# A change to a kernel

A Trainium2 kernel in raw Bass for eight cores. Each change is traced through the code before it is run; then its result is given, and at the end why.

## The inputs

From the reference program:

~~~python
D_MODEL = 1024
BATCH = 8
SEQ = 2048
DEPTH = 2
DEC_BATCH = 128
DEC_SEQ = 8
PAST_LEN = 16384
PAGE_SIZE = 128
MIX_WIDTH = D_MODEL
POOL_WIDTH = MIX_WIDTH // 2
CONV_WIDTH = MIX_WIDTH - POOL_WIDTH
POOL_WINDOWS = (2, 4, 8, 16)
N_POOL_GROUPS = len(POOL_WINDOWS)
POOL_GC = POOL_WIDTH // N_POOL_GROUPS
POOL_BUF = max(POOL_WINDOWS) - 1
CONV_K = 3
CONV_BUF = CONV_K - 1
N_CONV_HEADS = 8
D_FF = 4 * D_MODEL
PLE_DIM = 256
IN_COLS = POOL_WIDTH + 3 * CONV_WIDTH
EPS = 1e-6
kernel_name = "hybrid_pool_shortconv_decoder_step"
def setup_inputs(seed: int = 0) -> dict:
    key = jax.random.key(seed)
    ks = jax.random.split(key, 24)
    n = lambda k, s, sc=1.0: jax.random.normal(k, s, jnp.float32) * sc
    return {
        "x_prompt": n(ks[0], (BATCH, SEQ, D_MODEL)),
        "x_sample": n(ks[1], (DEC_BATCH, DEC_SEQ, D_MODEL)),
        "state_pool": n(ks[2], (DEPTH, DEC_BATCH, POOL_BUF, POOL_WIDTH)),
        "state_conv": n(ks[3], (DEPTH, DEC_BATCH, CONV_BUF, CONV_WIDTH)),
        "p_prompt": n(ks[4], (DEPTH, BATCH, SEQ, PLE_DIM)),
        "p_sample": n(ks[5], (DEPTH, DEC_BATCH, DEC_SEQ, PLE_DIM)),
        "norm_mix": 1.0 + n(ks[6], (DEPTH, D_MODEL), 0.05),
        "w_in": n(ks[7], (DEPTH, D_MODEL, IN_COLS), D_MODEL ** -0.5),
        "pool_w": n(ks[8], (DEPTH, N_POOL_GROUPS, POOL_GC, POOL_GC), POOL_GC ** -0.5),
        "pool_scale": 1.0 + n(ks[9], (DEPTH, POOL_WIDTH), 0.1),
        "conv_w": n(ks[10], (DEPTH, CONV_K, CONV_WIDTH), CONV_K ** -0.5),
        "conv_b": n(ks[11], (DEPTH, CONV_WIDTH), 0.02),
        "w_out": n(ks[12], (DEPTH, MIX_WIDTH, D_MODEL), MIX_WIDTH ** -0.5),
        "norm_mlp": 1.0 + n(ks[13], (DEPTH, D_MODEL), 0.05),
        "w_up": n(ks[14], (DEPTH, D_MODEL, D_FF), D_MODEL ** -0.5),
        "w_down": n(ks[15], (DEPTH, D_FF, D_MODEL), D_FF ** -0.5),
        "norm_ple": 1.0 + n(ks[16], (DEPTH, D_MODEL), 0.05),
        "w_ple_gate": n(ks[17], (DEPTH, D_MODEL, D_MODEL), D_MODEL ** -0.5),
        "w_ple_proj": n(ks[18], (DEPTH, PLE_DIM, D_MODEL), PLE_DIM ** -0.5),
        "norm_f": 1.0 + n(ks[19], (D_MODEL,), 0.05),
    }
~~~

## The kernel

This version passes the check below. Parts that the changes do not touch are left out, as marked.

~~~python
import numpy as np
from contextlib import ExitStack
import concourse.bass as bass
import concourse.mybir as mybir
from concourse.bass_utils import run_bass_kernel_spmd
F32 = mybir.dt.float32
BF16 = mybir.dt.bfloat16
AF = mybir.ActivationFunctionType
ALU = mybir.AluOpType
NCORES = 8
D = 1024
KT = 8
# ... lines 13 to 16 left out
DEPTH = 2
# ... lines 18 to 25 left out
TW = [512, 512, 512, 512, 128]
TOFF = [0, 512, 1024, 1536, 2048]
NTOK = SEQ + NS
NT = 5
SMP = 4
NSLOT = 9
V_NMIX, V_NMLP, V_NPLE, V_NF, V_PSC, V_CW, V_CB = 0, 16, 32, 48, 56, 64, 88
NVEC = 96
# ... lines 34 to 45 left out
CHAIN = {1: "a", 6: "a", 7: "a", 4: "a", 5: "b", 3: "b", 2: "e"}
IN_CHAIN_BEFORE = {6: 1, 7: 6, 4: 7, 3: 5}
ADDED_TO = {1: (0, 0), 2: (0, 0), 6: (0, 1), 3: (0, 1), 4: (1, 0), 5: (1, 1), 7: (1, 1)}
COMPLETES = {2: (0, 0), 3: (0, 1), 4: (1, 0), 7: (1, 1)}
# ... lines 50 to 55 stand in the diff
    kind, l, q, p, two = group
    products = [(kind, l, q, p, mp, i) for i in PRODUCTS for mp in two]
    sample = [({"uprod": "up", "prod": "down"}[kind], l, q, c, SMP) for c in range(2 * two[0], 2 * two[0] + 4)] if p == 0 else []
    return sample + products if group == mlp_groups(l)[0] else products + sample
def mlp_keys(l):
    return [key for group in mlp_groups(l) for key in group_keys(group)]
def group_of(key):
    kind, l, q, p, mp, i = key
    return kind, l, q, p, TWOS[mp // 2]
def neighbour(group, by):
    groups = mlp_groups(group[1])
    n = groups.index(group) + by
    return groups[n] if 0 <= n < len(groups) else None
# ... lines 69 to 74 stand in the diff
def gate_order(l):
    alone = lambda t: [(c, t) for c in range(KT)]
    woven = []
    for c in range(4):
# ... lines 79 to 91 left out
def shared(nm):
    return nm[0] == "fin" and nm[2] in (2, 3)
def applied_on_pool(nm, k):
    return shared(nm) and k in ((1, 3, 5) if nm[2] == 2 else (1, 4, 6))
def weight_blocks():
    out = []
    for l in range(DEPTH):
        for half in range(2):
            out += [("in", l, part * 2 + half) for part in (0, 2, 3, 1)]
# ... lines 101 to 108 left out
BLOCKS = weight_blocks()
BLOCK_NO = {b: i for i, b in enumerate(BLOCKS)}
def block_of(key):
    kind, l = key[0], key[1]
# ... lines 113 to 115 left out
    if kind in ("up", "down"):
        return (kind, l, key[2] * 4 + key[3] // 2)
    if kind in ("uprod", "prod"):
# ... lines 119 to 128 left out
class Plan:
# ... lines 130 to 135 left out
        self.at = None
        self.slot, self.loads, self.slot_user, self.free = {}, {}, [None] * NSLOT, [True] * NSLOT
# ... lines 138 to 141 left out
    def take_bank(self, key, hold=False):
        if self.oldest:
            self.next_bank = min((b for b in range(8) if b not in self.held and b not in self.open), key=lambda b: self.closed[b])
        while self.next_bank in self.held:
# ... lines 146 to 151 left out
        if key[0] in ("in", "out", "up", "down", "gate", "ple"):
            self.slot_user[self.slot[block_of(key)]] = key
        return b
    def more(self, limit=None):
        if limit is not None:
            self.limit = limit
        while self.issued < min(self.limit, len(BLOCKS)) and any(self.free):
            blk = BLOCKS[self.issued]
            s = self.free.index(True)
            if blk[0] == "sum" and blk[2] == 0:
                pairs = [i for i in range(NSLOT - 1) if self.free[i] and self.free[i + 1]]
                if not pairs:
                    break
                s = pairs[0]
            elif blk[0] == "sum":
                s = self.slot["sum", blk[1], 0] + 1
                assert self.free[s]
            self.slot[blk], self.free[s] = s, False
            self.before_load[blk] = self.slot_user[s]
            if blk[0] != "sum":
                self.loads.setdefault(self.at, []).append(blk)
            self.issued += 1
    def done_with(self, *blks):
        for blk in blks:
# ... lines 176 to 183 left out
        to = self.now + by
# ... lines 185 to 198 left out
    def unit(self, key, t, n=KT):
        self.at = key
        self.advance(n * (TW[t] / 2400.0 + 0.0025))
    def follow(self, nm, k, wait, lag, pace, gap=1.5, then=None, head=None, slow=0.0, late=0.3, behind=None):
        t = nm[2]
        gathered = gathers(nm)
        def square():
# ... lines 206 to 262 left out
        self.after(wait, square)
# ... lines 264 to 271 left out
        self.at = "end"
# ... lines 273 to 294 left out
        self.at = ("first", "lead", 1)
# ... lines 296 to 300 left out
        self.at = ("first", "end", 1)
# ... lines 302 to 310 left out
        self.at = ("in", 0, "b", 1, 3)
# ... lines 312 to 315 left out
        for half in in_halves(l):
# ... lines 317 to 335 left out
    def out_stage(self, l):
# ... lines 337 to 339 left out
        for c, t in by_tile():
            key = ("out", l, c, t)
            self.take_bank(key)
            if t not in (2, 3):
                self.follow(("mlp", l, t), c, 0.0, 5.0, 1.0, behind=sums if t == 1 else None)
            if (c, t) == (2, 2):
                for j in range(1, 5):
                    self.put("sums", mlp_groups(l)[0], j)
# ... lines 348 to 350 left out
    def mlp_stage(self, l):
# ... lines 352 to 354 left out
        for k in range(KT):
            self.follow(("mlp", l, 2), k, 2.0 + 3.2 * k, 5.0, 3.2, gap=20.0, slow=3.0)
            self.follow(("mlp", l, 3), k, 57.6 + 3.2 * k, 5.0, 3.2, gap=20.0, slow=3.0)
        tokens = {("prod", l, 3, 0, 3, 3): (1,), ("uprod", l, 0, 1, 0, 1): (2,), ("uprod", l, 0, 1, 1, 1): (3,), ("uprod", l, 0, 1, 0, 5): (4,)}
        self.limit = BLOCK_NO["gate", l, 0]
        for key in keys:
            small = key[0] in ("up", "down")
            if small:
                self.take_bank(key)
                if key[:3] == ("down", l, 3):
                    self.follow(("ple", l, SMP), key[3], 2.0, 8.0, 5.0, gap=6.0, late=5.0)
            else:
                kind, _, q, p, mp, i = key
                chain = ({"uprod": "uchain", "prod": "chain"}[kind], l, q, p, mp, CHAIN[i])
# ... lines 369 to 375 stand in the diff
                follower = neighbour(group_of(key), 1)
                if mp % 2 and i in WEIGHT_SUM_OF and follower and follower[3] == 0:
                    self.put("sums", follower, WEIGHT_SUM_OF[i])
# ... lines 379 to 384 stand in the diff
            if not small and i in (4, 3, 2):
                self.open.discard(self.bank[chain])
                self.closed[self.bank[chain]] = self.now
            if last[block_of(key)] == key:
                self.done_with(block_of(key))
# ... lines 390 to 396 stand in the diff
            self.follow(("ple", l, 2), k, 0.5 + 1.4 * k, 5.0, 2.0)
            self.follow(("ple", l, 3), k, 16.0 + 2.2 * k, 5.0, 1.5)
    def gate_stage(self, l):
        last = l == DEPTH - 1
        for c, t in gate_order(l):
            joined = ("fin" if last else "mix", l if last else l + 1, 1) if t == SMP else None
            nm = ("fin", l, t) if last else ("mix", l + 1, t)
            self.take_bank(("gate", l, c, t))
            self.take_bank(("ple", l, c, t))
            if last:
                later = t == 3 and on_pool(c, t)
                pace = {SMP: 0.5, 1: 1.1, 2: 1.3, 3: 0.6}.get(t, 2.0)
                self.follow(nm, c, 4.4 if later else 3.0, 3.5 if t == 3 else 4.5, pace, gap=1.0 if t == 3 else 1.5, then="store", head=joined)
            else:
                pace = 0.9 if t == SMP else 2.4 if t == 3 else 2.0
                self.follow(nm, c, 3.0, 4.5, pace, gap=10.0 if t == 3 else 1.5, head=joined,
                            slow=3.0 if t == 3 else 0.0)
            self.unit(("gate", l, c, t), t, 10)
            if c % 2 and t == 3:
                self.done_with(("gate", l, c // 2))
                if c == KT - 1:
                    self.done_with(("ple", l, 0))
PLAN = Plan()
def norm_column(nm):
    return {"mix": V_NMIX + nm[1] * 8, "mlp": V_NMLP + nm[1] * 8, "ple": V_NPLE + nm[1] * 8, "fin": V_NF}[nm[0]]
class Signal:
    def __init__(self, nc, es, name, known, by=1):
        self.sem, self.name, self.by, self.n = es.enter_context(nc.semaphore(name)), name, by, 0
        self.known, self.seen = None if known is None else known[name], {}
    def up(self, key=None):
        self.n += self.by
        self.seen[key] = self.n
        return self.by
    def at(self, key):
        return 1 if self.known is None else self.known[key]
def program(known):
    nc = bass.Bass("TRN2", target_bir_lowering=False)
    dt_in = lambda name, shape: nc.dram_tensor(name, shape, F32, kind="ExternalInput").ap()
    dt_out = lambda name, shape: nc.dram_tensor(name, shape, F32, kind="ExternalOutput").ap()
    x_p = dt_in("x_p", [4, 128, KT, 512])
    x_s = dt_in("x_s", [128, KT, NS])
    sp_in = dt_in("sp_in", [DEPTH, 128, 4, NSEQ * POOL_BUF])
    sc_in = dt_in("sc_in", [128, DEPTH, 4, NSEQ * CONV_BUF])
    p_in = dt_in("p_in", [DEPTH, 128, 2, NTOK])
    vecs = dt_in("vecs", [128, NVEC])
# ... lines 442 to 449 stand in the diff
    y_s = dt_out("y_s", [128, KT, NS])
    npp = dt_out("npp", [DEPTH, 128, 4, POOL_BUF])
    ncp = dt_out("ncp", [DEPTH, 128, 4, CONV_BUF])
    nps = dt_out("nps", [DEPTH, 128, 4, NSEQ * POOL_BUF])
    ncs = dt_out("ncs", [DEPTH, 128, 4, NSEQ * CONV_BUF])
    kept_sums = nc.dram_tensor("kept_sums", [DEPTH, 16, 4, 128, 1024], BF16).ap()
    plan = PLAN
    bank, steps, loads = plan.bank, plan.steps, plan.loads
    es = ExitStack()
    with es:
        sb = lambda name, shape, dt: es.enter_context(nc.sbuf_tensor(name, shape, dt))
        h = [sb(f"h{t}", [128, KT, TW[t]], F32) for t in range(NT)]
        xn = [sb(f"xn{t}", [128, KT, TW[t]], BF16) for t in range(NT)]
        fm_all = sb("fm", [128, KT * NTOK], BF16)
        fm = [fm_all[:, KT * TOFF[t]:KT * (TOFF[t] + TW[t])].rearrange("p (k n) -> p k n", k=KT) for t in range(NT)]
        ring = sb("ring", [128, NSLOT, KT * 256], BF16)
# ... lines 466 to 485 left out
        T_T = [af(0, 528), af(528, 528)]
# ... lines 487 to 490 left out
        TOKENS = {"uprod": {1: in_pE[:, 0:2048], 2: in_pE[:, 2048:4096], 4: in_arena[:, 0:2048]},
                  "prod": {1: spare[:, 0:2048], 2: spare[:, 2048:4096], 4: spare[:, 4096:6144]}}
# ... lines 493 to 501 left out
        def signal(name, by=1):
            made.append(Signal(nc, es, name, known, by))
            return made[-1]
        full = signal("full")
        sq, root, cE, cCV, zf, part, relu, fsq, sig, fold, scaled = [signal(n) for n in ("sq", "root", "cE", "cCV", "zf", "part", "relu", "fsq", "sig", "fold", "scaled")]
        sqv, xnd, cvp, win, tap, hres, tsum, whole, fsv, wsv, prod, pws, summed = [signal(n) for n in ("sqv", "xnd", "cvp", "win", "tap", "hres", "tsum", "whole", "fsv", "wsv", "prod", "pws", "summed")]
        const, add, eh_in, eh_out, kE, kS, kCV, cvh, hpool, rooted, wsum = [signal(n) for n in ("const", "add", "eh_in", "eh_out", "kE", "kS", "kCV", "cvh", "hpool", "rooted", "wsum")]
        slot_in = [signal(f"slot{i}", 16) for i in range(NSLOT)]
# ... lines 510 to 516 stand in the diff
        vcol = lambda c: vec[:, c:c + 1]
# ... lines 518 to 537 stand in the diff
                return
            for mp in mps:
                e.wait_ge(full.sem, full.at(was[:4] + (was[4][mp % 2], {1: 5, 2: 6, 3: 7, 4: 3}[j])))
            if was[3] == 0:
                e.wait_ge(sum_out[j - 1].sem, sum_out[j - 1].at(was))
        def weight_sums(e, group, j):
            kind, l, q, p, two = group
            for mp in two:
# ... lines 546 to 552 stand in the diff
                ahead = neighbour(group, -1)
                if ahead and j in (1, 2):
                    done, at = weight_sum_ready(2 * j, ahead, ahead[4][mp % 2])
                    e.wait_ge(done.sem, done.at(at))
# ... lines 557 to 559 left out
                if (kind, two, j, mp) == ("prod", TWOS[1], 1, 2):
                    e.wait_ge(tsum.sem, tsum.at((kind, l, q, p, 4, 1)))
                done, at = weight_sum_ready(j, group, mp)
                e.tensor_tensor(out=square(j), in0=a, in1=b, op=op).then_inc(done.sem, done.up(at))
        def kept(group, j):
            kind, l, q, p, two = group
            return kept_sums[l, q * 4 + (kind == "prod") * 2 + two[0] // 2, j - 1]
        def tokens_of(kind, p):
            return [xn[t] for t in PAIRS[p]] if kind == "uprod" else [fm[0], fm[1]]
        def token_sum(j, kind, p, k, n=1):
# ... lines 570 to 647 left out
        def tensor_program(e):
# ... lines 649 to 653 left out
            def weights_in(key, cc):
                blk = block_of(key)
                s = slot_in[plan.slot[blk]]
                e.wait_ge(s.sem, s.at(blk))
                if cc and BLOCK_NO[blk] < 4:
                    e.wait_ge(late_in[BLOCK_NO[blk]].sem, late_in[BLOCK_NO[blk]].at(blk))
            def product(key, cc, act, t, ready=None, n=KT):
                b, tw, blk = bank[key], TW[t], block_of(key)
# ... lines 662 to 666 left out
                mm.then_inc(full.sem, full.up(key))
# ... lines 668 to 671 left out
            def warm(i, n):
# ... lines 673 to 676 left out
                mm.then_inc(full.sem, full.up(key))
            def sum_squares(nm, q, first, last, k=None):
                b, tw = bank[("stat", nm)], TW[nm[2]]
                mm = e.matmul(ps[b][:, 0:tw], lhsT=ones[:], rhs=q[:, 0:tw], start=first, stop=last)
                mm.then_inc(full.sem, full.up(("stat", nm, k)))
            def behind(key):
                for step in steps.get(key, ()):
# ... lines 684 to 703 left out
                    elif step[0] == "fold":
                        _, l, i, gp = step
                        blk = ("out", l, i)
                        s = slot_in[plan.slot[blk]]
                        bank_free(step)
                        if gp == 0:
                            e.wait_ge(s.sem, s.at(blk))
# ... lines 711 to 715 left out
                        mm.then_inc(full.sem, full.up(step))
# ... lines 717 to 736 left out
            def lead(t, order):
                for i, k in order:
# ... lines 739 to 746 left out
                    if k == KT - 1:
                        mm.then_inc(full.sem, full.up(key))
            def share(key):
                kind, l, q, p, mp, i = key
                chain = ({"uprod": "uchain", "prod": "chain"}[kind], l, q, p, mp, CHAIN[i])
                group, blk, b = group_of(key), block_of(key), bank[chain]
# ... lines 753 to 756 left out
                else:
                    before = key[:5] + (IN_CHAIN_BEFORE[i],)
                    if kind == "prod":
# ... lines 760 to 766 left out
                if i in WEIGHT_SUM_OF:
                    s, at = weight_sum_ready(WEIGHT_SUM_OF[i], group, mp)
                    e.wait_ge(s.sem, s.at(at))
                if mp == 0 and (kind == "prod" or q == 0):
                    if i in TOKEN_SUM_OF:
                        e.wait_ge(tsum.sem, tsum.at((kind, l, q, p, TOKEN_SUM_OF[i], 1)))
                    elif kind == "uprod":
                        e.wait_ge(xnd.sem, xnd.at((("mlp", l, PAIRS[p][1 if i == 3 else 0]), KT - 1)))
                    else:
                        for c in {1: (2, 3), 2: (6, 7), 3: (6, 7)}[i]:
                            s, at = squared(l, q, c, PAIRS[p][1 if i == 3 else 0])
# ... lines 778 to 784 stand in the diff
                        act = token_sum(TOKEN_SUM_OF[i], kind, p, k)
                    else:
                        act = {1: lo[:, k, :], 2: lo[:, 4 + k, :], 3: hi[:, 4 + k, :]}[i]
                    mm = e.matmul(ps[b][:], lhsT=w, rhs=act, start=first and k == 0, stop=k == 3, skip_group_check=True)
                mm.then_inc(full.sem, full.up(key))
# ... lines 790 to 815 left out
            for l in range(DEPTH):
# ... lines 817 to 845 left out
                            e.wait_ge(fsq.sem, fsq.at(("up", l, q, KT - 1, t)))
                        product(key, c % 2, xn if key[0] == "up" else fm, t, normed(("mlp", l, t)) if key[:4] == ("up", l, 0, 0) else None)
                    behind(key)
                for c, t in gate_order(l):
# ... lines 850 to 860 left out
                    mm.then_inc(full.sem, full.up(key2))
                    behind(key)
            behind("end")
        def scalar_program(e):
            def take_root(nms):
                for nm in nms:
                    b, tw = bank[("stat", nm)], TW[nm[2]]
                    e.wait_ge(full.sem, full.at(("stat", nm, KT - 1 if nm[:2] == ("mix", 0) else None)))
# ... lines 869 to 878 left out
            def behind(key):
                for step in steps.get(key, ()):
                    if step[0] == "sq":
# ... lines 882 to 888 left out
                        if not gathers(nm):
                            if k == 0 and nm[0] == "fin":
                                e.wait_ge(full.sem, full.at(("gate", DEPTH - 1, KT - 1, 0)))
                            e.activation(out=xn[0 if nm[0] == "fin" else t][:, k, :], in_=h[t][:, k, :], func=AF.Square).then_inc(sq.sem, sq.up((nm, k)))
# ... lines 893 to 904 left out
                    elif step[0] == "fold":
                        _, l, i, gp = step
                        e.wait_ge(full.sem, full.at(step))
                        e.activation(out=ring[:, plan.slot[("out", l, i)], gp * 512:gp * 512 + 512], in_=ps[bank[step]][:], func=AF.Copy).then_inc(fold.sem, fold.up(step))
            def first_squares(nm, ks):
# ... lines 910 to 914 left out
                for k in ks:
                    e.wait_ge(x_part(t, k).sem, 16)
                    n = 8 * t + k
                    if n >= 10:
                        m = n - 10
                        e.wait_ge(full.sem, full.at(("stat", ("mix", 0, m // 8), m % 8)))
                    e.activation(out=first_sq[n % 10], in_=h[t][:, k, :], func=AF.Square).then_inc(sq.sem, sq.up((nm, k)))
            def copy_u(x):
                l, g, t = x
                b, tw = bank[("in", l, "u", g, t)], TW[t]
                e.wait_ge(full.sem, full.at(("in", l, "u", g, t)))
                was = u_before(x)
                if was:
                    e.wait_ge(win.sem, win.at(was))
                    if was[2] == SMP:
                        e.wait_ge(eh_out.sem, eh_out.at(was))
                    else:
                        e.wait_ge(kE.sem, kE.at(was))
# ... lines 933 to 936 left out
            def copy_c(x):
                l, g, t = x
                b, tw = bank[("in", l, "c", g, t)], TW[t]
                e.wait_ge(full.sem, full.at(("in", l, "c", g, t)))
                was = c_before(x)
                if was:
                    e.wait_ge(tap.sem, tap.at(("y",) + was))
                    e.wait_ge(kCV.sem, kCV.at(was))
                    e.wait_ge(zf.sem, zf.at(was))
                if x == (1, 0, 0):
                    e.wait_ge(prod.sem, prod.at((0, 7, 3)))
# ... lines 948 to 952 left out
            def first_tap(x):
# ... lines 954 to 957 left out
                was = c_last(x)
                if was:
                    e.wait_ge(tap.sem, tap.at(("y",) + was))
# ... lines 961 to 1002 left out
            for l in range(DEPTH):
# ... lines 1004 to 1017 left out
                def copy_part(key):
# ... lines 1019 to 1022 left out
                    if group:
                        _, _, wq, wp, two = group
# ... lines 1025 to 1034 left out
                    e.wait_ge(full.sem, full.at(key))
                    e.activation(out=PART[mp % 2][i], in_=ps[bank[("uchain", l, q, p, mp, CHAIN[i])]][:], func=AF.Copy).then_inc(part.sem, part.up(key))
                def relu_squared(q, p, two, i):
                    dm, dt = COMPLETES[i]
                    t = PAIRS[p][dt]
                    for mp in two:
                        key = ("uprod", l, q, p, mp, i)
                        if i == 4:
                            e.wait_ge(full.sem, full.at(key))
# ... lines 1044 to 1048 left out
                    for mp in two:
# ... lines 1050 to 1052 left out
                        e.activation(out=tokens_of("prod", p)[dt][:, 2 * mp + dm, :], in_=x, func=AF.Square).then_inc(fsq.sem, fsq.up(("up", l, q, 2 * mp + dm, t)))
                for key in mlp_keys(l):
# ... lines 1055 to 1062 left out
                    elif key[0] == "up":
                        _, _, q, c, t = key
                        x = ps[bank[key]][:, 0:TW[t]]
                        e.wait_ge(full.sem, full.at(key))
# ... lines 1067 to 1070 left out
                for c, t in gate_order(l):
                    key = ("gate", l, c, t)
                    b, tw, i = bank[key], TW[t], g_turns[key]
                    e.wait_ge(full.sem, full.at(key))
                    if i >= 2:
                        e.wait_ge(prod.sem, prod.at(g_keys[i - 2][1:]))
# ... lines 1077 to 1081 left out
            behind("end")
        def vector_program(e):
            def apply(nm, k):
                name, l, t = nm
# ... lines 1086 to 1091 stand in the diff
                        e.wait_ge(s.sem, s.at(stored_before[t]))
                    dst = yt[t % 2][:, k, 0:tw]
                else:
                    dst = xn[t][:, k, :]
                e.scalar_tensor_tensor(out=dst, in0=h[t][:, k, :], scalar=vcol(norm_column(nm) + k), in1=ps[b][:, 0:tw],
                                       op0=ALU.mult, op1=ALU.mult).then_inc(xnd.sem, xnd.up((nm, k)))
            def behind(key):
                for step in steps.get(key, ()):
# ... lines 1100 to 1105 left out
                    elif step[0] == "sum":
                        nm = step[1]
                        e.wait_ge(sq.sem, sq.at((nm, KT - 2)))
                        e.tensor_reduce(out=ssum7, in_=sqs[:, 0:KT - 1, :].rearrange("p k n -> p n k"), axis=mybir.AxisListType.X, op=ALU.add).then_inc(summed.sem, summed.up())
# ... lines 1110 to 1112 left out
            def token_sums(kind, l, q, p, j, half):
                lo, hi = tokens_of(kind, p)
                k = 2 * half
                block = lambda x, lower: x[:, 4 * lower + k:4 * lower + k + 2, :].rearrange("p k n -> p (k n)")
                T = lambda j: token_sum(j, kind, p, k, 2)
# ... lines 1118 to 1130 left out
                if j in (2, 4):
                    e.wait_ge(tsum.sem, tsum.at((kind, l, q, p, j // 2, half)))
                a = block(lo, 1) if j == 4 else block(hi, 0 if j == 1 else 1)
                b = {1: block(lo, 0), 3: block(hi, 0)}[j] if j % 2 else T(j // 2)
                e.tensor_tensor(out=T(j), in0=a, in1=b, op=ALU.subtract).then_inc(tsum.sem, tsum.up((kind, l, q, p, j, half)))
            def product_cv(x):
# ... lines 1137 to 1139 left out
                e.wait_ge(full.sem, full.at(("in", l, "v", g, t)))
# ... lines 1141 to 1146 left out
            def windows(x):
                l, g, t = x
                tw, w = TW[t], 2 << g
                E = E_of(x)
# ... lines 1151 to 1164 left out
                src = E
                if t == SMP or g == 1:
# ... lines 1167 to 1169 left out
                    for i in range(g + 1):
                        sh, v = 1 << i, (2 << i) - 1
                        T = T_T[i % 2]
                        e.wait_ge(win.sem, win.n)
                        e.tensor_tensor(out=T[:, v:n], in0=src[:, v:n], in1=src[:, v - sh:n - sh], op=ALU.add).then_inc(win.sem, win.up())
                        src = T
                else:
                    src = T_T[g % 2]
# ... lines 1178 to 1183 left out
                e.scalar_tensor_tensor(out=out, in0=tok(src), scalar=1.0 / w, in1=tok(E), op0=ALU.mult, op1=ALU.subtract).then_inc(win.sem, win.up(x if t else None))
                if t == 0:
# ... lines 1186 to 1188 left out
                    e.tensor_tensor(out=src[:, HE:HE + w - 1], in0=src[:, HE:HE + w - 1], in1=invcnt[:, 0:w - 1], op=ALU.mult).then_inc(win.sem, win.up())
                    e.wait_ge(win.sem, win.n)
                    e.tensor_tensor(out=out[:, 0:w - 1], in0=src[:, HE:HE + w - 1], in1=E[:, HE:HE + w - 1], op=ALU.subtract).then_inc(win.sem, win.up(x))
            def rest_of_conv(x):
# ... lines 1193 to 1202 left out
                e.wait_ge(full.sem, full.at(("in", l, "b", g, t)))
# ... lines 1204 to 1216 left out
            def first_square(t, k):
                n = 8 * t + k
                e.wait_ge(x_part(t, k).sem, 16)
                if n >= 10:
                    m = n - 10
                    e.wait_ge(full.sem, full.at(("stat", ("mix", 0, m // 8), m % 8)))
# ... lines 1223 to 1255 left out
            for l in range(DEPTH):
# ... lines 1257 to 1268 left out
                def residual(key, c, t):
                    e.wait_ge(full.sem, full.at(key))
# ... lines 1271 to 1274 left out
                def whole_part(key):
# ... lines 1276 to 1278 left out
                    e.wait_ge(full.sem, full.at(key))
                    e.tensor_tensor(out=x, in0=x, in1=ps[bank[("uchain", l, q, p, mp, CHAIN[i])]][:], op=ALU.add).then_inc(whole.sem, whole.up(key))
                def relu_squared(q, p, mp):
                    t = PAIRS[p][0]
                    x = PART[mp % 2][1]
                    e.wait_ge(whole.sem, whole.at(("uprod", l, q, p, mp, 2)))
                    e.scalar_tensor_tensor(out=fm[0][:, 2 * mp, :], in0=x, scalar=0.0, in1=x, op0=ALU.max, op1=ALU.mult).then_inc(fsv.sem, fsv.up(("up", l, q, 2 * mp, t)))
                def add_product(key):
# ... lines 1287 to 1291 left out
                    e.wait_ge(full.sem, full.at(key))
# ... lines 1293 to 1326 left out
                for c, t in gate_order(l):
                    key = ("gate", l, c, t)
                    tw, b2 = TW[t], bank[("ple", l, c, t)]
                    G = G_T[g_turns[key] % 2][:, 0:tw]
                    e.wait_ge(sig.sem, sig.at(key))
                    e.wait_ge(full.sem, full.at(("ple", l, c, t)))
                    if on_pool(c, t):
# ... lines 1334 to 1336 left out
                        e.tensor_tensor(out=TMP_T[i % 2][:, 0:tw], in0=G, in1=ps[b2][:, 0:tw], op=ALU.mult).then_inc(prod.sem, prod.up((l, c, t)))
                    else:
                        e.tensor_tensor(out=ps[b2][:, 0:tw], in0=G, in1=ps[b2][:, 0:tw], op=ALU.mult).then_inc(prod.sem, prod.up((l, c, t)))
                        e.wait_ge(prod.sem, prod.n)
# ... lines 1341 to 1343 left out
        def gpsimd_program(e):
            def load(blk):
                kind, l, i = blk
                s = plan.slot[blk]
                user = plan.before_load[blk]
                if user:
                    e.wait_ge(full.sem, full.at(user))
                if kind == "in":
                    dst, src = ring[:, s, :].rearrange("p (c n) -> p c n", c=2), w_in[l, i].rearrange("c p n -> p c n")
# ... lines 1353 to 1358 stand in the diff
                    if step[0] == "add" and step[2]:
                        nm, k = step[1], step[2]
                        n = gathered.index(nm)
                        acc = sqf[:, square_place(nm, 0), :]
# ... lines 1363 to 1366 left out
                        if k == KT - 1:
                            out = sqa[:, n % 2, :]
                            if n >= 2:
                                e.wait_ge(full.sem, full.at(("stat", gathered[n - 2], None)))
# ... lines 1371 to 1381 left out
                for blk in loads.get(key, ()):
                    load(blk)
            def head_u(x):
                l, g, t = x
                was = u_before(x)
                if was:
                    e.wait_ge(win.sem, win.at(was))
                if l == 1 and u_at[x] - u_at[(1, 0, 0)] < 4:
                    e.wait_ge(full.sem, full.at(("ple", 0, 7, 3)))
# ... lines 1391 to 1409 left out
            def head_cv(x):
                l, g, t = x
                was = c_before(x)
                if was:
                    e.wait_ge(tap.sem, tap.at(("y",) + was))
                if x == (1, 0, 0):
                    e.wait_ge(prod.sem, prod.at((0, 7, 3)))
# ... lines 1417 to 1453 left out
            for cc in range(2):
                for i in range(4):
                    o = slice(cc * KT * 128, (cc + 1) * KT * 128)
                    _, l, n = BLOCKS[i]
                    s = late_in[i] if cc else slot_in[i]
                    e.dma_start(out=ring[:, i, o], in_=w_in[l, n, cc]).then_inc(s.sem, s.up(BLOCKS[i]))
# ... lines 1460 to 1467 left out
            for l in range(DEPTH):
                for half in in_halves(l):
                    for grp in in_groups(l):
                        for g in (2 * half, 2 * half + 1):
# ... lines 1472 to 1479 left out
                                    keep_sum((l, g, t))
                                behind(("in", l, "v", g, t))
                                behind(("in", l, "b", g, t))
                for c, t in by_tile():
# ... lines 1484 to 1490 stand in the diff
                    key = ("gate", l, c, t)
                    if on_pool(c, t):
                        e.wait_ge(prod.sem, prod.at((l, c, t)))
# ... lines 1494 to 1496 left out
        def sync_program(e):
            def load_x(t):
                src = x_s if t == SMP else x_p[t]
                n = KT // len(x_in[t])
                for i, s in enumerate(x_in[t]):
                    e.dma_start(out=h[t][:, i * n:i * n + n, :], in_=src[:, i * n:i * n + n, :]).then_inc(s.sem, s.up(0))
            def store_y(t):
                i, nm = t % 2, ("fin", DEPTH - 1, t)
                n = 2 if shared(nm) else 4
                dst = y_s if t == SMP else y_p[t]
                for lo in range(0, KT, n):
# ... lines 1508 to 1513 left out
                    e.dma_start(out=dst[:, lo:lo + n, :], in_=yt[i][:, lo:lo + n, 0:TW[t]]).then_inc(s.sem, s.up(t))
# ... lines 1515 to 1519 left out
            e.dma_start(out=vec[:], in_=vecs).then_inc(vec_in.sem, vec_in.up(0))
# ... lines 1521 to 1528 left out
            for l in range(DEPTH):
# ... lines 1530 to 1533 left out
                e.dma_start(out=ncp[l], in_=carryCV[:]).then_inc(st_ncp.sem, st_ncp.up(l))
                e.wait_ge(eh_out.sem, eh_out.at((l, 3, SMP)))
                e.dma_start(out=nps[l], in_=EH[:]).then_inc(st_nps.sem, st_nps.up(l))
                e.dma_start(out=ncs[l], in_=CVH[:, l]).then_inc(st_ncs.sem, st_ncs.up(l))
# ... lines 1538 to 1554 stand in the diff
            for c, t in gate_order(DEPTH - 1):
                behind(("gate", DEPTH - 1, c, t))
            behind("end")
            for s in [st_npp, st_ncp, st_nps, st_ncs] + st_y:
# ... lines 1559 to 1580 left out
def kernel(x_prompt, x_sample, state_pool, state_conv, p_prompt, p_sample,
           norm_mix, w_in, pool_w, pool_scale, conv_w, conv_b, w_out,
           norm_mlp, w_up, w_down, norm_ple, w_ple_gate, w_ple_proj, norm_f):
    global _NC
    f = lambda a: np.ascontiguousarray(np.asarray(a, dtype=np.float32))
    if _NC is None:
        _NC = build()
    nc = _NC
    vecs = np.concatenate([
        f(norm_mix).reshape(16, 128), f(norm_mlp).reshape(16, 128), f(norm_ple).reshape(16, 128),
        f(norm_f).reshape(8, 128), f(pool_scale).reshape(8, 128), f(conv_w).reshape(24, 128),
        f(conv_b).reshape(8, 128)], axis=0)
    def blocks(w):
        w = f(w)
# ... lines 1595 to 1601 stand in the diff
    state_pool, state_conv = f(state_pool), f(state_conv)
    p_prompt, p_sample = f(p_prompt), f(p_sample)
    in_maps = []
    for c in range(NCORES):
        ss = slice(c * NSEQ, (c + 1) * NSEQ)
        m = dict(shared)
        m["x_p"] = f(x_prompt[c].reshape(4, 512, KT, 128).transpose(0, 3, 2, 1))
        m["x_s"] = f(x_sample[ss].reshape(NS, KT, 128).transpose(2, 1, 0))
        m["sp_in"] = f(state_pool[:, ss].reshape(DEPTH, NSEQ * POOL_BUF, 4, 128).transpose(0, 3, 2, 1))
        m["sc_in"] = f(state_conv[:, ss].reshape(DEPTH, NSEQ * CONV_BUF, 4, 128).transpose(3, 0, 2, 1))
        pt = np.concatenate([p_prompt[:, c], p_sample[:, ss].reshape(DEPTH, NS, PLE)], axis=1)
        m["p_in"] = f(pt.reshape(DEPTH, NTOK, 2, 128).transpose(0, 3, 2, 1))
# ... lines 1614 to 1616 left out
    y_prompt = np.stack([R[c]["y_p"].transpose(0, 3, 2, 1).reshape(SEQ, D) for c in range(NCORES)], axis=0)
    y_sample = np.concatenate([R[c]["y_s"].transpose(2, 1, 0).reshape(NSEQ, DSEQ, D) for c in range(NCORES)], axis=0)
    rows = lambda a: a.transpose(0, 3, 2, 1)
    new_pool_prompt = np.stack([rows(R[c]["npp"]).reshape(DEPTH, POOL_BUF, 512) for c in range(NCORES)], axis=1)
    new_conv_prompt = np.stack([rows(R[c]["ncp"]).reshape(DEPTH, CONV_BUF, 512) for c in range(NCORES)], axis=1)
    new_pool_sample = np.concatenate([rows(R[c]["nps"]).reshape(DEPTH, NSEQ, POOL_BUF, 512) for c in range(NCORES)], axis=1)
    new_conv_sample = np.concatenate([rows(R[c]["ncs"]).reshape(DEPTH, NSEQ, CONV_BUF, 512) for c in range(NCORES)], axis=1)
    return (y_prompt.astype(np.float32), y_sample.astype(np.float32), new_pool_prompt.astype(np.float32),
            new_conv_prompt.astype(np.float32), new_pool_sample.astype(np.float32), new_conv_sample.astype(np.float32))
~~~

## The check

Each version is built for the chip and then run in the instruction-level simulator with its race detector on. The run must end, and the outputs must be finite and agree with the reference within bounds. A version can fail by a data race, a semaphore race, a deadlock, NaN or inf, wrong values, a read of memory that it has not written, or a refusal by the build. The simulator fills memory that was never written with NaN and refuses most reads of bytes that still belong to an earlier tile. The race detector takes semaphore waits and drains, with what follows from them, as order. Queue order serves between TensorE's matmuls and transposes, except in the row-tile case below; on another engine it does not order a compute instruction's write after an earlier compute instruction's read, whatever the distance. It also counts as data races, when nothing orders them, two engines on one PSUM bank and 32-partition quadrant, reads included; two matmuls from different row tiles of one tiling mode into one bank and quadrant; and two Pool instructions in which different Q7 cores both read or both write the same 16 partitions, the cores being counted from each operand's start partition. A wait on an engine's compute instruction covers its earlier compute instructions. Most reads of SBUF or PSUM bytes last written under another tensor's name are refused, padding included.

## Change 1, to the kernel above

~~~diff
--- before.py
+++ after.py
@@ -50,6 +50,7 @@
 FIRST_PART = {2: 1, 7: 5, 3: 6}
 WEIGHT_SUM_OF = {5: 1, 6: 2, 7: 3, 3: 4}
 TOKEN_SUM_OF = {5: 1, 6: 2, 7: 3, 4: 4}
+QUARTERS = ((0, 0), (0, 1), (1, 1), (1, 0))
 def mlp_groups(l):
     return [(kind, l, q, p, two) for p in range(2) for q in range(4) for kind in ("uprod", "prod") for two in TWOS]
 def group_keys(group):
@@ -69,6 +70,15 @@
 def sums_on_vector(group, j):
     ahead = neighbour(group, -1)
     return j == 3 if ahead is None else ahead[0] == "uprod"
+def sums_in_xn(group):
+    kind, l, q, p, two = group
+    n = 4 * q + 2 * (kind == "prod") + two[0] // 2
+    return p == 1 and n % 2 == 0 and n <= 12
+def place_before(group):
+    was = neighbour(group, -1)
+    while was and sums_in_xn(was) != sums_in_xn(group):
+        was = neighbour(was, -1)
+    return was
 def completing(kind, l, q, c, t):
     p, mp = t // 2, c // 2
     return (kind, l, q, p, mp, {v: i for i, v in COMPLETES.items()}[c % 2, t % 2])
@@ -369,7 +379,7 @@
                 if i in (1, 5, 2):
                     self.open.add(self.take_bank(chain))
                 self.slot_user[self.slot[block_of(key)]] = key
-                if i in WEIGHT_SUM_OF:
+                if i in WEIGHT_SUM_OF and not sums_in_xn(group_of(key)):
                     self.slot_user[self.slot[("sum", l, mp % 2)]] = key
             self.at = key
             if not small:
@@ -379,6 +389,8 @@
                 for j in tokens.get(key, ()):
                     for half in range(2):
                         self.put("tokens", "uprod", l, 0, 1, j, half)
+                if key == ("prod", l, 3, 1, 1, 6):
+                    self.more(BLOCK_NO["gate", l, 1])
                 if key == ("prod", l, 3, 1, 3, 1):
                     self.more(len(BLOCKS))
             self.unit(key, SMP if small else 0, KT if small else 4)
@@ -390,7 +402,7 @@
             if key == ("down", l, 3, KT - 1, SMP):
                 for k in range(KT):
                     self.follow(("ple", l, 0), k, 12.0 + 6.0 * k, 5.0, 5.0, gap=6.0, slow=3.0)
-                    self.follow(("ple", l, 1), k, 66.0 + 6.0 * k, 5.0, 5.0, gap=6.0, slow=3.0)
+                    self.follow(("ple", l, 1), k, 90.0 + 6.0 * k, 5.0, 3.0, gap=14.0, slow=3.0)
         self.done_with(("sum", l, 0), ("sum", l, 1))
         self.oldest = False
         for k in range(KT):
@@ -442,8 +454,8 @@
     w_in = dt_in("w_in", [DEPTH, 8, 2, 128, KT * 128])
     pool_w = dt_in("pool_w", [DEPTH, 128, 4, 128])
     w_out = dt_in("w_out", [DEPTH, 4, 128, KT, 256])
-    w_up = dt_in("w_up", [DEPTH, 16, 128, KT, 256])
-    w_down = dt_in("w_down", [DEPTH, 16, 128, KT, 256])
+    w_up = dt_in("w_up", [DEPTH, 16, 128, 4, 512])
+    w_down = dt_in("w_down", [DEPTH, 16, 128, 4, 512])
     w_gate = dt_in("w_gate", [DEPTH, 4, 128, KT, 256])
     w_ple = dt_in("w_ple", [DEPTH, 128, 2, D])
     y_p = dt_out("y_p", [4, 128, KT, 512])
@@ -510,7 +522,7 @@
         late_in = [signal(f"late{i}", 16) for i in range(4)]
         x_in = [[signal(f"x{t}_{i}", 16) for i in range(n)] for t, n in enumerate((4, 4, 2, 2, 1))]
         sum_out = [signal(f"sum_out{j}", 16) for j in range(1, 5)]
-        sum_in = [signal(f"sum_in{j}", 16) for j in range(1, 5)]
+        sum_in = [[signal(f"sum_in{j}{place}", 16) for j in range(1, 5)] for place in ("ring", "xn")]
         vec_in, cvh_in, eh_load, pw_in, p_load = [signal(n, 16) for n in ("vec_in", "cvh_in", "eh_load", "pw_in", "p_load")]
         st_npp, st_ncp, st_nps, st_ncs = [signal(n, 16) for n in ("st_npp", "st_ncp", "st_nps", "st_ncs")]
         st_y = [signal(f"st_y{i}", 16) for i in range(4)]
@@ -518,20 +530,27 @@
         stored_before = {SMP: 0, 2: SMP, 3: 1}
         root_copy = {2: Z_T, 3: EH[:].rearrange("p a b -> p (a b)")[:, 0:512]}
         def wcol(blk, cc, k):
+            if blk[0] in ("up", "down"):
+                return weight_part(blk, cc, k // 4)[:, k % 4, :]
             o = (cc * KT + k) * 128 if blk[0] == "in" else k * 256 + cc * 128
             return ring[:, plan.slot[blk], o:o + 128]
         def weight_part(blk, cc, half):
-            return ring[:, plan.slot[blk], :].rearrange("p (k c n) -> p k c n", k=KT, c=2)[:, 4 * half:4 * half + 4, cc, :]
-        def weight_sum(l, j, mp=None):
-            s = plan.slot["sum", l, 0]
-            both = ring[:, s:s + 2, :].rearrange("p a n -> p (a n)")[:, (j - 1) * 1024:j * 1024]
+            o = QUARTERS.index((cc, half)) * 512
+            return ring[:, plan.slot[blk], o:o + 512].rearrange("p (k n) -> p k n", k=4)
+        def weight_sum(group, j, mp=None):
+            s = plan.slot["sum", group[1], 0]
+            place = xn[1][:].rearrange("p k n -> p (k n)") if sums_in_xn(group) else ring[:, s:s + 2, :].rearrange("p a n -> p (a n)")
+            both = place[:, (j - 1) * 1024:j * 1024]
             return both if mp is None else both[:, mp % 2 * 512:mp % 2 * 512 + 512]
         def weight_sum_ready(j, group, mp):
             if group[3] == 1:
-                return sum_in[j - 1], group
+                return sum_in[sums_in_xn(group)][j - 1], group
             return (wsv if sums_on_vector(group, j) else wsum), (group, mp, j)
         def weight_sum_last_used(e, group, j, mps):
-            was = neighbour(group, -1)
+            was = place_before(group)
+            if was is None and sums_in_xn(group):
+                e.wait_ge(full.sem, full.at(("uprod", group[1], 3, 0, 3, 4)))
+                return
             if was is None:
                 e.wait_ge(full.sem, full.at(plan.before_load["sum", group[1], 0]))
                 e.wait_ge(full.sem, full.at(plan.before_load["sum", group[1], 1]))
@@ -546,7 +565,7 @@
                 blk = block_of((kind, l, q, p, mp, 1))
                 s = slot_in[plan.slot[blk]]
                 e.wait_ge(s.sem, s.at(blk))
-                square = lambda j: weight_sum(l, j, mp).rearrange("p (k n) -> p k n", k=4)
+                square = lambda j: weight_sum(group, j, mp).rearrange("p (k n) -> p k n", k=4)
                 a11, a12, a21, a22 = [weight_part(blk, cc, half) for cc in range(2) for half in range(2)]
                 a, b, op = {1: (a21, a22, ALU.add), 2: (square(1), a11, ALU.subtract), 3: (a11, a21, ALU.subtract), 4: (a12, square(2), ALU.subtract)}[j]
                 weight_sum_last_used(e, group, j, (mp,))
@@ -778,7 +797,7 @@
                             e.wait_ge(s.sem, s.at(at))
                 for k in range(4):
                     if i in WEIGHT_SUM_OF:
-                        w = weight_sum(l, WEIGHT_SUM_OF[i], mp)[:, k * 128:k * 128 + 128]
+                        w = weight_sum(group, WEIGHT_SUM_OF[i], mp)[:, k * 128:k * 128 + 128]
                     else:
                         w = weight_part(blk, 1 if i == 4 else 0, 0 if i == 1 else 1)[:, k, :]
                     if i in TOKEN_SUM_OF:
@@ -1086,6 +1105,8 @@
                 b, tw = bank[("stat", nm)], TW[t]
                 if k == 0:
                     e.wait_ge(root.sem, root.at(nm))
+                if (name, t, k) == ("ple", 1, 0):
+                    e.wait_ge(full.sem, full.at(("uprod", l, 3, 1, 1, 7)))
                 if name == "fin":
                     if t >= 2 and (k % 4 == 0 or k == 5):
                         s = st_y[2 * (t % 2) + k // 4]
@@ -1353,6 +1374,8 @@
                 else:
                     w = w_ple[l] if kind == "ple" else {"out": w_out, "up": w_up, "down": w_down, "gate": w_gate}[kind][l, i % 16]
                     dst, src = ring[:, s, :], w.rearrange("p a b -> p (a b)")
+                    if kind in ("up", "down") and i >= 16:
+                        dst, src = dst[:, 0:1536], src[:, 0:1536]
                 e.dma_start(out=dst, in_=src).then_inc(slot_in[s].sem, slot_in[s].up(blk))
             def behind(key):
                 for step in steps.get(key, ()):
@@ -1484,7 +1507,7 @@
                     behind(("out", l, c, t))
                 for key in mlp_keys(l):
                     behind(key)
-                    if key == ("uprod", l, 3, 1, 3, 6):
+                    if key == ("prod", l, 3, 1, 1, 5):
                         e.wait_ge(full.sem, full.at(key))
                         e.dma_start(out=pT, in_=p_in[l]).then_inc(p_load.sem, p_load.up(l))
                 for c, t in gate_order(l):
@@ -1538,17 +1561,18 @@
                 if l + 1 < DEPTH:
                     e.wait_ge(tap.sem, tap.at(("y",) + last_in(l)))
                     e.dma_start(out=Z_T, in_=pool_w[l + 1].rearrange("p a b -> p (a b)")).then_inc(pw_in.sem, pw_in.up(l + 1))
-                for group in mlp_groups(l):
+                groups = mlp_groups(l)
+                for group in groups[:15] + [groups[16], groups[15]] + groups[17:]:
                     for j in (1, 2, 4, 3):
                         if group[3] == 0:
                             for mp in group[4]:
                                 done, at = weight_sum_ready(j, group, mp)
                                 e.wait_ge(done.sem, done.at(at))
-                            e.dma_start(out=kept(group, j), in_=weight_sum(l, j)).then_inc(sum_out[j - 1].sem, sum_out[j - 1].up(group))
+                            e.dma_start(out=kept(group, j), in_=weight_sum(group, j)).then_inc(sum_out[j - 1].sem, sum_out[j - 1].up(group))
                         else:
                             weight_sum_last_used(e, group, j, group[4])
                             e.wait_ge(sum_out[j - 1].sem, sum_out[j - 1].at(group[:3] + (0,) + group[4:]))
-                            e.dma_start(out=weight_sum(l, j), in_=kept(group, j)).then_inc(sum_in[j - 1].sem, sum_in[j - 1].up(group))
+                            e.dma_start(out=weight_sum(group, j), in_=kept(group, j)).then_inc(sum_in[sums_in_xn(group)][j - 1].sem, sum_in[sums_in_xn(group)][j - 1].up(group))
                 if l + 1 < DEPTH:
                     e.wait_ge(full.sem, full.at(("prod", l, 3, 1, 3, 4)))
                     e.dma_start(out=EH[:], in_=sp_in[l + 1]).then_inc(eh_load.sem, eh_load.up(l + 1))
@@ -1595,7 +1619,10 @@
         l, kk, n = w.shape
         w = w.reshape(l, kk // 1024, KT, 128, n // 256, 256)
         return f(w.transpose(0, 1, 4, 3, 2, 5).reshape(l, kk // 1024 * (n // 256), 128, KT, 256))
-    shared = dict(vecs=f(vecs.T), w_in=f(blocks(w_in).reshape(DEPTH, 8, 128, KT, 2, 128).transpose(0, 1, 4, 2, 3, 5).reshape(DEPTH, 8, 2, 128, KT * 128)), w_out=blocks(w_out), w_up=blocks(w_up), w_down=blocks(w_down),
+    def quarters(w):
+        b = blocks(w).reshape(DEPTH, 16, 128, 2, 4, 2, 128)
+        return f(np.stack([b[:, :, :, half, :, cc] for cc, half in QUARTERS], axis=3).reshape(DEPTH, 16, 128, 4, 512))
+    shared = dict(vecs=f(vecs.T), w_in=f(blocks(w_in).reshape(DEPTH, 8, 128, KT, 2, 128).transpose(0, 1, 4, 2, 3, 5).reshape(DEPTH, 8, 2, 128, KT * 128)), w_out=blocks(w_out), w_up=quarters(w_up), w_down=quarters(w_down),
                   w_gate=blocks(w_ple_gate), pool_w=f(f(pool_w).transpose(0, 3, 1, 2)),
                   w_ple=f(f(w_ple_proj).reshape(DEPTH, 2, 128, D).transpose(0, 2, 1, 3)))
     x_prompt, x_sample = f(x_prompt), f(x_sample)
~~~

### Trace

1. Hunks in order:
 - `QUARTERS` fixes the (cc, half) order of a weight slot.
 - `sums_in_xn` and `place_before` send some weight sums to `xn[1]`.
 - `slot_user` of the sum slots skips those groups.
 - `self.more(BLOCK_NO["gate", l, 1])` comes at `("prod", l, 3, 1, 1, 6)`.
 - ple tile 1 gets times 90, 3.0 and gap 14.
 - `w_up` and `w_down` become [.., 128, 4, 512].
 - `sum_in` becomes two lists of four.
 - `wcol`, `weight_part`, `weight_sum`, `weight_sum_ready` and `weight_sum_last_used` follow the new places.
 - `weight_sums` and `share` pass the group.
 - `apply` gets a wait for ple, tile 1, k 0.
 - Loads with i >= 16 take 1536 columns.
 - The `pT` load waits on a later key.
 - The sync loop swaps groups 15 and 16.
 - The host packs quarters.

2. Host layout. `blocks(w)` gives [2, 16, 128, 8, 256], reshaped to [.., half 2, k 4, cc 2, 128]. `b[:, :, :, half, :, cc]` is [2, 16, 128, 4, 128]; stacking four on axis 3 gives 2048 columns, with quarter r at 512r and k at 128k inside it. `weight_part` reads `o = QUARTERS.index((cc, half)) * 512`, then `"p (k n) -> p k n", k=4`. For `wcol` with k=5, cc=1: half 1, quarter 2, k%4=1, hence column 1024+128. The host put exactly that block there.

3. Does pass p=1 read the quarter no longer loaded? Quarter 3 is (1, 0), columns 1536 to 2047. `share` uses `weight_part(blk, 1 if i == 4 else 0, 0 if i == 1 else 1)`: i=1 gives (0,0), i=2 gives (0,1), i=4 gives (1,1). Products 5, 6, 7, 3 use sums. `weight_sums` reads a21 = (1,0), but p=1 loads its sums from `kept`, and sample products exist only `if p == 0`. The block index line for uprod and prod is left out; `i % 16` fits i >= 16 meaning p=1. No printed reader needs the missing quarter.

4. Which groups move? With two starting at 0 or 2, n = 4q + 2(prod) + two[0]//2 runs 0 to 15 over p=1, list indices 16 to 31. Even n up to 12 go to `xn[1]`: indices 16, 18, ..., 28. Index 30 (n=14) and the odd ones stay in the ring. `xn[1]` holds 8*512 = 4096 bf16; j=4 ends at 4096. The fit is exact.

5. Who still reads `xn[1]` when group 16 is loaded? It holds mlp tile 1, read by uprod products and token sums of p=0. The load waits `full.at(("uprod", group[1], 3, 0, 3, 4))`. `PRODUCTS` is left out, but `IN_CHAIN_BEFORE` puts 4 after 7, 6 and 1. The j order 1, 2, 4, 3 with users 5, 6, 3, 7 fits 3 before 7. Product 2 reads `lo`, which is `xn[0]`. The Trainium skill's TensorE page says matmuls start and complete in program order, so this wait covers every earlier `xn[1]` read. Token sums of p=0 uprod are made at q=0 and PE waits on `tsum`, so they are covered through PE. Prod groups read `fm`.

6. Refill order. Index 18: `place_before` skips 17 and finds 16; for each j it waits on products 5, 6, 7, 3 of group 16 for both mp. Index 17: 16 differs, 15 matches, so it waits on group 15's products and, since `was[3] == 0`, on `sum_out` at group 15. Index 28 finds 26; 29 finds 27; 30 finds 29; 31 finds 30. Each reuse has a wait on its own predecessor.

7. Could two fills of one semaphore overlap? Loads for 16 (xn) and 17 (ring) may be in flight together, and the DMA page wants one semaphore per in-flight slot. `sum_in[sums_in_xn(group)][j - 1]` separates them. Within the xn list, j of group 18 is issued after PE used j of group 16, and PE had waited for that increment. No two increments of one semaphore overlap.

8. Does the sync swap deadlock? The order is 0 to 14, 16, 15, 17. Group 16 waits for PE through index 13, whose sums need `sum_out` only up to 12; those stores were issued earlier. It also waits on `sum_out` of group 0, long complete. Group 15's sums need group 14's stores, already issued before 16. Then 17 needs the store of 15, which precedes it. No cycle appears.

9. Who writes `xn[1]` next? Vector's apply of ("ple", l, 1). Its new wait is `full.at(("uprod", l, 3, 1, 1, 7))`, the last sum-using product of group 28 by the order in step 5. Later k on Vector follow that wait, so the write comes after all sum reads.

10. Could ScalarE write squares into `xn[1]` earlier? The line is `if not gathers(nm)` with `out=xn[0 if nm[0] == "fin" else t]`. `gathers` is left out. The mlp tiles 2 and 3, with long gaps and `slow=3.0`, have ple tiles 0 and 1 as their like, while ple 2 and 3 carry no `slow`; that points to ple 1 being gathered on Pool, its squares not landing in `xn[1]`. This stays the main unseen point.

11. Can the new Vector wait block PE? A p=1 product lasts 4*0.2158 = 0.863 µs, a group of 14 about 12.1 µs. Group 28 starts near 145 µs after the last sample product, and product 7 ends near 155. The last square is asked for at 90+42 = 132; lag 5, slow 3 and gap 14 would put the first apply near 154. `follow`'s body is left out, so this is an estimate. At that point the wait is on a product issued at about the same place, so Vector holds back little that PE needs. The longer times evidently put the apply there.

12. Pool. The `pT` load waits on a key later than before, after `behind(key)`; Pool has no p=1 weight sums to make, and everything PE needs for that key stands earlier in Pool's order. Releasing gate 0 one key later only takes a free slot, and `load` waits on its last user. Skipping `slot_user` for xn groups leaves group 31 as the ring's last user, which is right.

13. New operands: a matmul's `lhsT` from `xn[1]` is SBUF bf16 [128,128]; the sync DMA is bf16 to bf16; the casting load stays on Pool. Four more semaphores keep the total near 90 of the 256 on the core, of which some are reserved.

14. No fault was found. The riskiest access is the weight sums in `xn[1]` against ple tile 1; the apply side closes with `("uprod", l, 3, 1, 1, 7)` and the fill side with `("uprod", ..., 3, 0, 3, 4)`. What remains is the unseen `gathers` and the placement of the apply, where a data race or deadlock could hide. The forecast is a pass.

Verdict before the run: it passes the check (chance of passing: 82 in 100).

### Result

The version passed the check. It also gave the right result on a Trainium2 chip.

## Why change 1 passed

A near version failed with a semaphore race:

~~~text
SemaphoreRace: PE (I-3516) waits for semaphore $166 sum_in1 >= 32, which can be met by SP (I-20612) (incremented it to 32) and also by SP (I-20631) (incremented it to 48): on hardware the wait may pass after either.
~~~

From that version to this one:

~~~diff
--- before.py
+++ after.py
@@ -523,5 +523,5 @@
         x_in = [[signal(f"x{t}_{i}", 16) for i in range(n)] for t, n in enumerate((4, 4, 2, 2, 1))]
         sum_out = [signal(f"sum_out{j}", 16) for j in range(1, 5)]
-        sum_in = [signal(f"sum_in{j}", 16) for j in range(1, 5)]
+        sum_in = [[signal(f"sum_in{j}{place}", 16) for j in range(1, 5)] for place in ("ring", "xn")]
         vec_in, cvh_in, eh_load, pw_in, p_load = [signal(n, 16) for n in ("vec_in", "cvh_in", "eh_load", "pw_in", "p_load")]
         st_npp, st_ncp, st_nps, st_ncs = [signal(n, 16) for n in ("st_npp", "st_ncp", "st_nps", "st_ncs")]
@@ -545,5 +545,5 @@
         def weight_sum_ready(j, group, mp):
             if group[3] == 1:
-                return sum_in[j - 1], group
+                return sum_in[sums_in_xn(group)][j - 1], group
             return (wsv if sums_on_vector(group, j) else wsum), (group, mp, j)
         def weight_sum_last_used(e, group, j, mps):
@@ -1573,5 +1573,5 @@
                             weight_sum_last_used(e, group, j, group[4])
                             e.wait_ge(sum_out[j - 1].sem, sum_out[j - 1].at(group[:3] + (0,) + group[4:]))
-                            e.dma_start(out=weight_sum(group, j), in_=kept(group, j)).then_inc(sum_in[j - 1].sem, sum_in[j - 1].up(group))
+                            e.dma_start(out=weight_sum(group, j), in_=kept(group, j)).then_inc(sum_in[sums_in_xn(group)][j - 1].sem, sum_in[sums_in_xn(group)][j - 1].up(group))
                 if l + 1 < DEPTH:
                     e.wait_ge(full.sem, full.at(("prod", l, 3, 1, 3, 4)))
~~~

The easiest place to break is the fill count. Groups 16, 18, …, 28 of `mlp_groups(l)` now go to `xn[1]`, the other p=1 groups to the ring. `place_before` makes a fill wait only for the last group in the same place, so a fill of one place can be issued before PE has waited on the other place's fill.

The near version kept one `sum_in` per j. In layer 0 SP fills 16, 17, 18 in that order, raising `sum_in1` to 16, 32 and 48. PE's wait `>= 32` is then the one for group 17, since only these fills raise `sum_in1`, by 16 each. The increment to 48 is group 18's, which waits for PE's use of group 16, not for PE's use of group 17 nor for group 17's fill to land. That is the reported race, and the message states the rule. The Trainium skill's DMA page agrees: one semaphore per in-flight slot, since another DMA's early engine completions can fill the count.

Here `sum_in[sums_in_xn(group)][j - 1]` gives each place its own count: 16 and 18 take the xn one to 16 and 32, 17 takes the ring one to 16. A second increment in one place is issued only after PE used, and so had waited for, the first. The fill, the `up` and PE's wait all use the same index.

The trace in hindsight. The forecast was right. Step 7 decided it and tied the split semaphores to the skill's rule; it named 16 and 17 in flight, while the counts in the near version's message point to 17 and 18. Step 12 is false in "Releasing gate 0 one key later": `self.more(BLOCK_NO["gate", l, 1])` at `("prod", l, 3, 1, 1, 6)` lets gate 0 load earlier than before, when only `("prod", l, 3, 1, 3, 1)` raised the limit. Steps 5 and 9 inferred the product order, since `PRODUCTS` is left out; step 10 guessed at `gathers`, and step 11 estimated times without the body of `follow`. The pass settles steps 10 and 11 for the outcome, since no race or deadlock came up, though not their reasons.

To carry over. When a change splits one refilled buffer into two places whose refills wait only on their own place's last use, check that each place also has its own DMA completion semaphore. Count the increments in issue order and ask, for each wait, whether the next increment is ordered after it or after the increments it counts.
